# A change to a kernel

A Trainium2 kernel in Tile. Each change is traced through the code before it is run; then its result is given, and at the end why.

## The inputs

From the reference program:

~~~python
D_MODEL = 1024
BATCH = 1
SEQ = 512
DEPTH = 2
CHUNK = 64
Q_BLOCK = 128
N_MIXERS = 2
N_RET_LAYERS = (DEPTH + 1) // 2
N_DIFF_LAYERS = DEPTH // 2
MIX_WIDTH = D_MODEL
MEM_LEN = 256
MEM_HEADS = 4
MEM_HEAD_DIM = 64
MEM_WIDTH = MEM_HEADS * MEM_HEAD_DIM
MAIN_WIDTH = MIX_WIDTH - MEM_WIDTH
RET_HEADS = 6
RET_V_DIM = MAIN_WIDTH // RET_HEADS
RET_QK_DIM = RET_V_DIM // 2
DIFF_HEADS = 6
DIFF_HEAD_DIM = MAIN_WIDTH // (2 * DIFF_HEADS)
DIFF_V_DIM = 2 * DIFF_HEAD_DIM
IN_WIDTH = 3 * MAIN_WIDTH + MEM_WIDTH
FFN_DIM = -(-8 * D_MODEL // (3 * 256)) * 256
EPS = 1e-6
kernel_name = 'hybrid_retention_diffattn_block'
_drawn_inputs = setup_inputs
def setup_inputs(seed: int = 0) -> dict:
    key = jax.random.key(seed)
    ks = jax.random.split(key, 24)
    n = jax.random.normal
    f = jnp.float32
    def gain(k, shape):
        return 1.0 + 0.02 * n(k, shape, f)
    return {
        'x': n(ks[0], (BATCH, SEQ, D_MODEL), f),
        'mem': n(ks[1], (BATCH, MEM_LEN, D_MODEL), f),
        'attn_norm_w': gain(ks[2], (DEPTH, D_MODEL)),
        'w_in': n(ks[3], (DEPTH, D_MODEL, IN_WIDTH), f) * D_MODEL ** -0.5,
        'w_out': n(ks[4], (DEPTH, MIX_WIDTH, D_MODEL), f) * MIX_WIDTH ** -0.5,
        'mem_norm_w': gain(ks[5], (D_MODEL,)),
        'w_mem_kv': n(ks[6], (DEPTH, D_MODEL, 2 * MEM_WIDTH), f) * D_MODEL ** -0.5,
        'mem_q_norm_w': gain(ks[7], (DEPTH, MEM_HEAD_DIM)),
        'mem_k_norm_w': gain(ks[8], (DEPTH, MEM_HEAD_DIM)),
        'ret_gn_w': gain(ks[9], (N_RET_LAYERS, RET_HEADS, RET_V_DIM)),
        'diff_q_norm_w': gain(ks[10], (N_DIFF_LAYERS, DIFF_HEAD_DIM)),
        'diff_k_norm_w': gain(ks[11], (N_DIFF_LAYERS, DIFF_HEAD_DIM)),
        'diff_lambda_q1': 0.1 * n(ks[12], (N_DIFF_LAYERS, DIFF_HEAD_DIM), f),
        'diff_lambda_k1': 0.1 * n(ks[13], (N_DIFF_LAYERS, DIFF_HEAD_DIM), f),
        'diff_lambda_q2': 0.1 * n(ks[14], (N_DIFF_LAYERS, DIFF_HEAD_DIM), f),
        'diff_lambda_k2': 0.1 * n(ks[15], (N_DIFF_LAYERS, DIFF_HEAD_DIM), f),
        'diff_subln_w': gain(ks[16], (N_DIFF_LAYERS, DIFF_V_DIM)),
        'ffn_norm_w': gain(ks[17], (DEPTH, D_MODEL)),
        'w_gate_up': n(ks[18], (DEPTH, D_MODEL, 2 * FFN_DIM), f) * D_MODEL ** -0.5,
        'w_down': n(ks[19], (DEPTH, FFN_DIM, D_MODEL), f) * FFN_DIM ** -0.5,
    }
def setup_inputs(seed=0):
    import zlib
    import numpy as np
    out = dict(_drawn_inputs(seed))
    spreads = {}
    factors = {'mem_norm_w': 8.0,
     'mem_q_norm_w': 8.0,
     'mem_k_norm_w': 8.0,
     'ret_gn_w': 4.634,
     'diff_q_norm_w': 5.833,
     'diff_k_norm_w': 6.27,
     'diff_lambda_q2': 200.0,
     'diff_subln_w': 109.597,
     'ffn_norm_w': 2.803,
     'diff_lambda_q1': 2.959}
    for name, (base, spread) in spreads.items():
        noise = np.random.default_rng([zlib.crc32(name.encode()), seed]).standard_normal(out[name].shape)
        drawn = base * np.exp(spread * noise) if base else spread * noise
        out[name] = __import__('jax').numpy.asarray(drawn.astype(out[name].dtype))
    for name, factor in factors.items():
        out[name] = (out[name] * factor).astype(out[name].dtype)
    return out
~~~

## The kernel

This version passes the check below. Parts that the changes do not touch are left out, as marked.

~~~python
import heapq
import math
from contextlib import ExitStack
import numpy as np
import concourse.bass as bass
import concourse.tile as tile
from concourse import mybir
from concourse._compat import with_exitstack
from concourse.masks import make_identity
F32 = mybir.dt.float32
F32R = mybir.dt.float32r
AF = mybir.ActivationFunctionType
ALU = mybir.AluOpType
AX = mybir.AxisListType
P = 128
D = 1024
T = 512
M = 256
KT = D // P
TT = T // P
DEPTH = 2
H = 6
HM = 4
DH = 64
MAIN = 768
FFN = 2816
NF = FFN // P
EPS = 1e-6
LAM_INIT = 0.8 - 0.6 * math.exp(-0.3)
SUBS = ((0, 8), (8, 16), (16, 22))
CW = 1024
C_ATT, C_FFN, C_MEM = 0, 16, 32
C_MQ, C_MK, C_GN, C_DQ, C_DK, C_SUB, C_LAM = 40, 42, 44, 50, 51, 52, 53
NPAR = C_LAM + 4 * DH
def in_blocks(layer):
    r = lambda a, n: list(range(a, a + n))
    if layer == 0:
        out = [("v1", r(1280, 256) + r(2304, 256)), ("v0", r(768, 512))]
        for p in range(3):
            out += [(f"q{p}", r(p * P, P)), (f"k{p}", r(384 + p * P, P))]
        out += [(f"g{h}", r(1536 + h * P, P)) for h in range(H)]
    else:
        q0, q1, q2 = [(f"qk{p}", r(p * 256, 256) + r(768 + p * 256, 256)) for p in range(3)]
        v0, v1, qc = ("v0", r(1536, 512)), ("v1", r(2048, 256)), ("qc", r(2304, 256))
        out = [q0, v0, qc, q1, q2, v1]
    return out
KV_AT = (2, 0)
# ... lines 48 to 67 left out
SPECS = chunk_specs()
INDEX = {s[0]: i for i, s in enumerate(SPECS)}
DELAY = {("pe", "act"): 0.20, ("pe", "dve"): 0.20, ("act", "pe"): 0.23, ("act", "dve"): 0.14,
         ("act", "pool"): 0.17, ("dve", "pe"): 0.20, ("dve", "act"): 0.13, ("dve", "pool"): 0.16,
         ("pool", "pe"): 0.20, ("pool", "dve"): 0.06, ("pool", "act"): 0.08}
EARLY = 0.3
def region(ap):
    step = ap.ap[0][0]
    lo = ap.offset % step
    return ap.tensor.name, lo, lo + 1 + sum(s * (n - 1) for s, n in ap.ap[1:])
def free_size(ap):
    n = 1
    for d in ap.shape[1:]:
        n *= d
    return n
class Weave:
    def __init__(self):
        self.n, self.q = 0, []
        self.clock = {"pe": 0.0, "dve": 0.0, "act": 0.0, "pool": 0.0, "dma": 0.0}
        self.written = {}
        self.floor = self.last = self.cur = 0.0
    @property
    def t(self):
        return self.clock["pe"]
    def add(self, gen, delay=0.0):
        heapq.heappush(self.q, (self.t + delay, self.n, gen))
        self.n += 1
    def run(self, engine, us, outs, ins):
        start = max(self.clock[engine], self.floor)
        for ap in ins + outs:
# ... lines 98 to 106 left out
        self.last = end
        self.cur = max(self.cur, end + 0.2)
    def backlog(self):
        return max(self.clock["dve"], self.clock["act"]) - self.t
    def step(self):
        due, _, gen = heapq.heappop(self.q)
        self.clock["pe"] = max(self.t, due - EARLY)
        self.cur = 0.0
        try:
            delay = next(gen)
        except StopIteration:
            return
        due = max(self.t, self.cur) if delay is None else self.t + delay
        heapq.heappush(self.q, (due, self.n, gen))
        self.n += 1
    def pump(self):
        while self.q and self.q[0][0] <= self.t + EARLY:
            self.step()
    def until(self, cond):
        for _ in range(100000):
            if cond():
                return
            self.step()
        raise RuntimeError("the side streams wait for each other")
class Engine:
    def __init__(self, weave, name, engine):
        self.weave, self.name, self.engine = weave, name, engine
    def __getattr__(self, op):
        call = getattr(self.engine, op)
        def go(out, *args, **kw):
            named = [v for k, v in kw.items() if isinstance(v, bass.AP) and k != "accum_out"]
            ins = [v for v in args if isinstance(v, bass.AP)] + named
            outs = [out] + [v for k, v in kw.items() if k == "accum_out"]
            n = free_size(ins[0] if op == "tensor_reduce" else out)
            if self.name == "pe":
                us = max(0.107, n * 0.000417) * (1 if ins[0].dtype == F32R or op == "transpose" else 4)
            elif self.name == "act":
                us = 0.09 + 0.00084 * n + 0.19 * ("accum_out" in kw)
            elif self.name == "pool":
                us = 0.3 + 0.165 * n if kw.get("op") == ALU.pow else 0.17 + 0.0021 * n
            elif self.name == "dma":
                us = n * P * 4 / 360e3
            else:
                us = 0.07 + 0.00104 * n + 0.06 * any(free_size(v) == 1 and n > 1 for v in ins[1:])
            if self.name == "dma":
                self.weave.clock["dma"] = max(self.weave.clock["dma"], self.weave.t)
            self.weave.run(self.name, us, outs, ins)
            return call(out, *args, **kw)
        return go
@with_exitstack
def body(ctx: ExitStack, tc: tile.TileContext, x_d, mem_d, w_d, par_d, dec_d, ali_d, out_d):
    nc = tc.nc
    const = ctx.enter_context(tc.tile_pool(name="const", bufs=1))
    sb = ctx.enter_context(tc.tile_pool(name="sb", bufs=1))
    ps = ctx.enter_context(tc.tile_pool(name="ps", bufs=1, space=bass.MemoryType.PSUM))
    W = Weave()
    V, A, G = Engine(W, "dve", nc.vector), Engine(W, "act", nc.scalar), Engine(W, "pool", nc.gpsimd)
    TE, DMA = Engine(W, "pe", nc.tensor), Engine(W, "dma", nc.sync)
    uid = [0]
    def nm(s):
        uid[0] += 1
        return f"{s}_{uid[0]}"
    def page(tag, shape, bufs, dt=F32):
        return sb.tile(shape, dt, tag=tag, name=nm(tag), bufs=bufs)
    CAP = {"wk": 12, "qk": 16, "zo": 6, "tab": 3, "ps": 8, "acc": 4, "o": 2}
    free = dict(CAP)
    banks = [0.0] * CAP["ps"]
    def need(tag, n, also=None):
        W.until(lambda: free[tag] >= n and (also is None or free[also] >= n))
        for z in (tag, also) if also else (tag,):
            free[z] -= n
    def take(**tags):
        while any(free[tag] < n for tag, n in tags.items()):
            yield 0.5
        for tag, n in tags.items():
            free[tag] -= n
    def give(tag, n):
        free[tag] += n
        if tag == "ps":
            for _ in range(n):
                heapq.heappush(banks, W.last)
    def wk(shape, dt=F32):
        return page("wk", shape, CAP["wk"] + 1, dt)
    def qk(shape, dt=F32R):
        return page("qk", shape, CAP["qk"], dt)
    def zo(shape, dt=F32):
        return page("zo", shape, CAP["zo"], dt)
    def tab(shape):
        return page("tab", shape, 3)
    def small(n):
        return page("sm", [P, n], 34)
    def bank():
        b = ps.tile([P, 512], F32, tag="ps", name=nm("ps"), bufs=CAP["ps"])
        W.written[region(b[:, :])[0]] = [(0, 512, heapq.heappop(banks), "dve")]
        return b
    def acc():
        need("ps", 1, "acc")
        return bank()
    def f(ap):
        return ap.bitcast(F32)
    ident = const.tile([P, P], F32, name="ident")
    make_identity(nc, ident)
    ones = const.tile([P, P], F32, name="ones")
    nc.vector.memset(ones, 1.0)
    mhalf = const.tile([P, 16], F32, name="mhalf")
    nc.vector.memset(mhalf, -0.5)
    mvH = const.tile([P, 2, HM, P], F32R, name="mvH")
    mvL = const.tile([P, 2, HM, P], F32R, name="mvL")
    nc.gpsimd.memset(f(mvH), 0.0)
    nc.gpsimd.memset(f(mvL), 0.0)
    mkH = const.tile([P, 2, M], F32R, name="mkH")
    mkL = const.tile([P, 2, M], F32R, name="mkL")
    xT = [const.tile([P, T], F32, name=f"xT{k}") for k in range(KT)]
    par = const.tile([P, NPAR], F32, name="par")
    der = const.tile([P, 8], F32, name="der")
    def col(c):
        return par[:, c:c + 1]
    def mm3(out, a, b, start, stop):
        (aH, aL), (bH, bL) = a, b
        TE.matmul(out, lhsT=aH, rhs=bH, start=start, stop=False)
        TE.matmul(out, lhsT=aH, rhs=bL, start=False, stop=False)
        TE.matmul(out, lhsT=aL, rhs=bH, start=False, stop=stop)
    def transpose(out, src):
        TE.transpose(out, src, ident)
    def split_h(dH, src, scale=None):
        if scale is None:
            A.activation(dH, src, AF.Copy)
        else:
            A.activation(dH, src, AF.Copy, scale=scale)
    def split_l(dH, dL, src, scale=None):
        if scale is None:
            V.tensor_tensor(dL, src, f(dH), op=ALU.subtract)
        else:
            V.scalar_tensor_tensor(dL, src, scale, f(dH), op0=ALU.mult, op1=ALU.subtract)
    def split(dH, dL, src, scale=None):
        split_h(dH, src, scale)
        split_l(dH, dL, src, scale)
    def split_later(*parts):
        for dH, _, *src in parts:
            split_h(dH, *src)
        yield
        for p in parts:
            split_l(*p)
    def power(dst, src, n):
        G.tensor_tensor(dst, src, mhalf[:, :n], op=ALU.pow)
    loaded, staged = {}, {}
    def stage_load(i):
        if i in loaded or i >= len(SPECS):
            return
        n = SPECS[i][4] * len(SPECS[i][5])
        raw = page("wr", [P, CW], 3)
        parts = 2 if i < 4 else 1
        cuts = [slice(j * n // parts, (j + 1) * n // parts) for j in range(parts)]
        for s in cuts:
            DMA.dma_start(raw[:, s], w_d[i][:, s])
        loaded[i] = raw, cuts, n
    def stage(i):
        if i in staged or i >= len(SPECS):
            return
        stage_load(i)
        raw, cuts, n = loaded[i]
        W.floor = W.t
        wH = page("wh", [P, CW], 3, F32R)
        wL = page("wl", [P, CW], 3, F32R)
        for s in cuts:
            split_h(wH[:, s], raw[:, s])
            if SPECS[i][0][0] == "in" and SPECS[i][0][1] == 1:
                G.tensor_tensor(wL[:, s], raw[:, s], f(wH[:, s]), op=ALU.subtract)
            else:
                split_l(wH[:, s], wL[:, s], raw[:, s])
        W.floor = 0.0
        staged[i] = [t[:, :n].rearrange("p (k n) -> p k n", k=SPECS[i][4]) for t in (wH, wL)]
    def chunk(*key, ahead=2):
        i = INDEX[key]
        for j in range(ahead + 1 if i > 3 else 1):
            stage(i + j)
        top = max(staged)
        for j in range(top + 1, top + 3):
            stage_load(j)
        return staged.pop(i)
    def xw_page():
        return page("xw", [P, T], 2 * KT, F32R)
    def add_square(sq_sum, s, first):
        if first:
            A.activation(sq_sum, s, AF.Square)
        else:
            sq = tab([P, T])[:, :sq_sum.shape[1]]
            A.activation(sq, s, AF.Square)
            G.tensor_tensor(sq_sum, sq_sum, sq, op=ALU.add)
    def sum_squares(srcs, ntok):
        sq_sum = tab([P, T])[:, :ntok]
        for k, s in enumerate(srcs):
            add_square(sq_sum, s, k == 0)
        return sq_sum
    class Norm:
        pass
    def token_norm(srcs, ntok, out, bc=False, sq_sum=None, after=lambda: None):
        n = ntok // P
        if sq_sum is None:
            yield from take(tab=2)
            sq_sum = sum_squares(srcs, ntok)
        give("tab", 1)
        after()
        yield
        yield from take(ps=1)
        pr = bank()
        for t in range(n):
            TE.matmul(pr[:, t:t + 1], lhsT=sq_sum[:, t * P:(t + 1) * P], rhs=ones[:, 0:1], start=True, stop=True)
        give("tab", 1)
        m, e, r = [page("r", [P, TT], 8)[:, :n] for _ in range(3)]
        V.tensor_scalar(m, pr[:, :n], 1.0 / D, EPS, op0=ALU.mult, op1=ALU.add)
        V.tensor_scalar(e, m, EPS, None, op0=ALU.mult)
        power(r, m, n)
        give("ps", 1)
        out.m, out.em, out.r = m, e, r
        if bc:
            yield from take(wk=1)
            diag = wk([P, T])
            for t in range(TT):
                V.tensor_scalar(diag[:, t * P:(t + 1) * P], ident, r[:, t:t + 1], None, op0=ALU.mult)
            yield
            yield from take(ps=1, tab=1)
            pb = bank()
            TE.matmul(pb, lhsT=ones, rhs=diag, start=True, stop=True)
            give("wk", 1)
            out.bc = tab([P, T])
            A.activation(out.bc, pb, AF.Copy)
            give("ps", 1)
    def norm_x(c, bc=False):
        xw = []
        for k in range(KT):
            h_, l_ = xw_page(), xw_page()
            split(h_, l_, xT[k], scale=col(c + k))
            xw.append((h_, l_))
        nrm = Norm()
        W.add(token_norm(xT, T, nrm, bc))
        W.pump()
        return xw, nrm
    def first_norm(c, nrm):
        xw, sq_sum = [], tab([P, T])
        free["tab"] -= 2
        def before(i):
            for k in (2 * i, 2 * i + 1):
                h_, l_ = xw_page(), xw_page()
                split(h_, l_, xT[k], scale=col(c + k))
                xw.append((h_, l_))
            for k in (2 * i, 2 * i + 1):
                add_square(sq_sum, xT[k], k == 0)
            if i == 3:
                W.add(token_norm(None, T, nrm, sq_sum=sq_sum))
        return xw, before
    def tok_block(layer, name, xw, evac, before=lambda i: None):
        accs = []
        for i in range(4):
            before(i)
            wH, wL = chunk("in", layer, name, i)
            for t in range(TT):
                ts = slice(t * P, (t + 1) * P)
                if i == 0:
                    accs.append(acc())
                for kk in range(2):
                    k = 2 * i + kk
                    mm3(accs[t], (xw[k][0][:, ts], xw[k][1][:, ts]), (wH[:, kk, :], wL[:, kk, :]), k == 0, k == KT - 1)
                if i == 3:
                    evac(t, accs[t])
                W.pump()
    def tok_block_half(layer, name, xw, evac):
        ws = [chunk("in", layer, name, i, ahead=2 - i) for i in range(2)]
        for t in range(TT):
            a = acc()
            ts = slice(t * P, (t + 1) * P)
            for k in range(KT):
                w = ws[k // 4]
                mm3(a[:, :256], (xw[k][0][:, ts], xw[k][1][:, ts]), (w[0][:, k % 4, :], w[1][:, k % 4, :]), k == 0, k == KT - 1)
                if k == KT - 1:
                    evac(t, a[:, :256])
                if k % 4 == 3:
                    W.pump()
    def feat_tile(a, w, acts, first=True, last=True):
        for i, (k, act) in enumerate(acts):
            mm3(a, (w[0][:, k, :], w[1][:, k, :]), act, first and i == 0, last and i == len(acts) - 1)
            W.pump()
    def group_norm(src, em, groups, dst):
        n = groups * DH
        sq = wk([P, n])
        A.activation(sq, src, AF.Square)
        ms = small(groups)
        V.tensor_reduce(ms, sq.rearrange("p (g d) -> p g d", d=DH), axis=AX.X, op=ALU.add)
        mt, q = small(groups), small(groups)
        V.tensor_scalar(mt, ms, 1.0 / DH, em, op0=ALU.mult, op1=ALU.add)
        power(q, mt, groups)
        yield
        V.tensor_tensor(dst.rearrange("p (g d) -> p g d", d=DH), src.rearrange("p (g d) -> p g d", d=DH),
                                q.unsqueeze(2).to_broadcast([P, groups, DH]), op=ALU.mult)
    def head_norm(z, po, em):
        sq = wk([P, TT, P])
        A.activation(sq, po.rearrange("p (t e) -> p t e", t=TT), AF.Square)
        ms, mt, q = small(TT), small(TT), small(TT)
        V.tensor_reduce(ms, sq, axis=AX.X, op=ALU.add)
        V.scalar_tensor_tensor(mt, ms, 1.0 / P, em, op0=ALU.mult, op1=ALU.add)
        power(q, mt, TT)
        yield
        V.tensor_tensor(z, po.rearrange("p (t e) -> p t e", t=TT), q.unsqueeze(2).to_broadcast([P, TT, P]), op=ALU.mult)
    def mem_load(layer):
        if layer == 0:
            free["qk"] -= 8
            hs, ls = [[qk([P, 2, M]) for _ in range(4)] for _ in range(2)]
        else:
            hs, ls = [[page("v", [P, 3, M], 8, F32R) for _ in range(3)] for _ in range(2)]
        raws = [zo([P, 2, M]) for _ in range(4)]
        free["zo"] -= 4
        n = 2 if layer == 0 else 3
        wm = [(hs[k // n][:, k % n, :], ls[k // n][:, k % n, :]) for k in range(KT)]
        srcs = [raws[k // 2][:, k % 2, :] for k in range(KT)]
        def load(kp):
            DMA.dma_start(raws[kp], mem_d[kp])
        def prepare(kp):
            for k in (2 * kp, 2 * kp + 1):
                split(*wm[k], srcs[k], scale=col(C_MEM + k))
        return wm, srcs, load, prepare
    def mem_kv(layer, mem, before=lambda i: None):
        wm, srcs, load, prepare = mem
        need("ps", 2, "o")
        accs = [bank() for _ in range(2)]
        for i in range(4):
            before(i)
            wH, wL = chunk("kv", layer, i)
            for m in range(2):
                ms = slice(m * P, (m + 1) * P)
                for kk in range(2):
                    k = 2 * i + kk
                    mm3(accs[m], (wm[k][0][:, ms], wm[k][1][:, ms]), (wH[:, kk, :], wL[:, kk, :]), k == 0, k == KT - 1)
                    W.pump()
        if layer == 0:
            give("qk", 8)
        mem_norm = Norm()
        W.add(mem_side(layer, accs, srcs, mem_norm), 1.0)
        return mem_norm
    def mem_side(layer, accs, srcs, nrm):
        for m in range(2):
            for par_ in range(2):
                src = accs[m][:, 256:512].rearrange("p (a b d) -> p a b d", a=2, b=2)[:, :, par_, :]
                o = slice(par_ * DH, (par_ + 1) * DH)
                dH, dL = [z[:, m].rearrange("p (a b) d -> p a b d", b=2)[:, :, par_, o] for z in (mvH, mvL)]
                split(dH, dL, src)
        yield from token_norm(srcs, M, nrm, after=lambda: give("zo", 4))
        yield from take(wk=2)
        mkn = []
        for m in range(2):
            mkn.append(wk([P, 256]))
            yield from group_norm(accs[m][:, :256], nrm.em[:, m:m + 1], 4, mkn[m])
        give("ps", 2)
        give("o", 2)
        yield
        for m in range(2):
            yield from take(ps=1)
            pt = bank()
            for hp in range(2):
                transpose(pt[:, hp * P:(hp + 1) * P], mkn[m][:, hp * P:(hp + 1) * P])
            ms = slice(m * P, (m + 1) * P)
            split(mkH[:, :, ms], mkL[:, :, ms], pt[:, :256].rearrange("p (a b) -> p a b", a=2), scale=col(C_MK + layer))
            give("ps", 1)
            yield
        give("wk", 2)
        nrm.done = True
    def qc_evac(layer, t, a, nrm, qcs):
        while not hasattr(nrm, "r"):
            yield 1.0
        yield from take(wk=1)
        qn = wk([P, 256])
        yield from group_norm(a, nrm.em[:, t:t + 1], 4, qn)
        give("ps", 1)
        give("acc", 1)
        yield
        yield from take(ps=1)
        pt = bank()
        for hp in range(2):
            transpose(pt[:, hp * P:(hp + 1) * P], qn[:, hp * P:(hp + 1) * P])
        ts = slice(t * P, (t + 1) * P)
        yield from split_later((qcs[0][:, :, ts], qcs[1][:, :, ts], pt[:, :256].rearrange("p (a b) -> p a b", a=2),
                                der[:, layer:layer + 1]))
        give("wk", 1)
        give("ps", 1)
        qcs[2].append(t)
    def qc_pages():
        return page("qc", [P, 2, T], 2, F32R), page("qc", [P, 2, T], 2, F32R), []
    def mem_attention(qcs, mem_norm, opage, done, pages):
        while len(qcs[2]) < TT or not hasattr(mem_norm, "done"):
            yield 1.0
        yield
        for hp in range(2):
            yield from take(ps=1, o=1)
            po = bank()
            for par_ in range(2):
                rows = slice(par_ * DH, (par_ + 1) * DH)
                hm = 2 * hp + par_
                yield from take(wk=6)
                pts = [wk([P, 2, M]) for _ in range(2)]
                sums, rs = small(4), small(4)
                yield from take(ps=2)
                scs = [bank(), bank()]
                for t in range(TT):
                    mm3(scs[t // 2][:, t % 2 * M:(t % 2 + 1) * M], (qcs[0][rows, hp, t * P:(t + 1) * P], qcs[1][rows, hp, t * P:(t + 1) * P]),
                        (mkH[rows, hp, :], mkL[rows, hp, :]), True, True)
                for tp in range(2):
                    mn = small(2)
                    V.tensor_reduce(mn, scs[tp].rearrange("p (a m) -> p a m", a=2), axis=AX.X, op=ALU.min)
                    for u in range(2):
                        A.activation(pts[tp][:, u, :], scs[tp][:, u * M:(u + 1) * M], AF.Exp, bias=mn[:, u:u + 1],
                                     scale=-1.0, accum_out=sums[:, 2 * tp + u:2 * tp + u + 1])
                give("ps", 2)
                yield
                V.reciprocal(rs, sums)
                for t in range(TT):
                    p_ = pts[t // 2][:, t % 2, :]
                    V.tensor_scalar(p_, p_, rs[:, t:t + 1], None, op0=ALU.mult)
                yield
                parts = []
                for m in range(2):
                    yield from take(ps=1)
                    tb = bank()
                    for t in range(TT):
                        transpose(tb[:, t * P:(t + 1) * P], pts[t // 2][:, t % 2, m * P:(m + 1) * P])
                    pH, pL = wk([P, T], F32R), wk([P, T], F32R)
                    yield from split_later((pH, pL, tb, mem_norm.r[:, m:m + 1]))
                    give("ps", 1)
                    parts.append((pH, pL))
                    yield
                for m in range(2):
                    mm3(po, (mvH[:, m, hm, :], mvL[:, m, hm, :]), parts[m], par_ == 0 and m == 0, par_ == 1 and m == 1)
                give("wk", 6)
            yield from pages()
            oH, oL = opage(), opage()
            yield from split_later((oH, oL, po))
            give("ps", 1)
            give("o", 1)
            done.append((oH, oL))
    def transpose_head(z):
        tb = bank()
        for t in range(TT):
            transpose(tb[:, t * P:(t + 1) * P], z[:, t, :])
        return tb
    def retention_layer(layer, xw, nrm, mem, before):
        vt = [(page("v", [P, MAIN], 8, F32R), page("v", [P, MAIN], 8, F32R)) for _ in range(TT)]
        qcs = qc_pages()
        oT, om, sg = {}, [], {}
        r2 = page("r", [P, TT], 8)
        def evac_v1(t, a):
            split(vt[t][0][:, 512:], vt[t][1][:, 512:], a[:, :256])
            W.add(qc_evac(layer, t, a[:, 256:512], nrm, qcs))
        tok_block(layer, "v1", xw, evac_v1, before)
        for i in range(4):
            mem[2](i)
        def evac_v0(t, a):
            split(vt[t][0][:, :512], vt[t][1][:, :512], a)
            give("ps", 1)
            give("acc", 1)
        tok_block(layer, "v0", xw, evac_v0)
        mem_norm = mem_kv(layer, mem, mem[3])
        W.until(lambda: hasattr(nrm, "r"))
        V.tensor_tensor(r2, nrm.r, nrm.r, op=ALU.mult)
        diag = wk([P, T])
        for t in range(TT):
            V.tensor_scalar(diag[:, t * P:(t + 1) * P], ident, nrm.r[:, t:t + 1], None, op0=ALU.mult)
        need("ps", 1)
        pb = bank()
        TE.matmul(pb, lhsT=ones, rhs=diag, start=True, stop=True)
        give("ps", 1)
        need("tab", 1)
        rb = tab([P, T])
        A.activation(rb, pb, AF.Copy)
        pairs = set()
        def qk_proj(p):
            res = []
            for c in "qk":
                a = acc()
                feat_tile(a, chunk("in", layer, f"{c}{p}", 0), list(enumerate(xw)))
                W.until(lambda: free["qk"] >= 7)
                need("qk", 2)
                pairs.add(f"{c}{p}")
                h_, l_ = qk([P, T]), qk([P, T])
                split(h_, l_, a)
                give("ps", 1)
                give("acc", 1)
                res.append((h_, l_))
            return res
        def attend(h, qh, kh):
# ... lines 594 to 650 left out
            y = sg[h]
            V.scalar_tensor_tensor(y, tb, col(C_GN + h), y, op0=ALU.mult, op1=ALU.mult)
            give("ps", 1)
            oH, oL = qk([P, T]), qk([P, T])
            yield from split_later((oH, oL, y))
            oT[h] = (oH, oL)
            give("zo", 1)
            give("wk", 1)
        started = [0]
        def out_pages():
            while free["qk"] < (2 if started[0] == H else 7 if "k2" in pairs else 11):
                yield 0.5
            yield from take(qk=2)
        def lane(p, qh, kh):
            for h in (2 * p, 2 * p + 1):
                while started[0] < h or W.backlog() > 4.0:
                    yield 0.5
                W.add(attend(h, qh, kh))
                yield 1.0
        W.add(mem_attention(qcs, mem_norm, lambda: qk([P, T]), om, out_pages))
        for p in range(3):
            qh, kh = qk_proj(p)
            W.add(lane(p, qh, kh), 2.0)
        for h in range(H):
            a = acc()
            feat_tile(a, chunk("in", layer, f"g{h}", 0), list(enumerate(xw)))
            W.until(lambda: free["wk"] >= 6)
            need("wk", 1)
            y = wk([P, T])
            V.tensor_tensor(y, a, rb, op=ALU.mult)
            give("ps", 1)
            give("acc", 1)
            A.activation(y, y, AF.Silu)
            sg[h] = y
        return oT, om
    def diff_layer(layer, xw, nrm, mem_norm):
        lam, subw, dqn = der[:, 2:3], der[:, 3:4], der[:, 4:5]
        vt = [(page("v", [P, MAIN], 8, F32R), page("v", [P, MAIN], 8, F32R)) for _ in range(TT)]
        qcs = qc_pages()
        oT, om = {}, []
        vready = [set(), set()]
        def evac_v0(t, a):
            W.until(lambda: hasattr(nrm, "r"))
            split(vt[t][0][:, :512], vt[t][1][:, :512], a, scale=nrm.r[:, t:t + 1])
            give("ps", 1)
            give("acc", 1)
            vready[0].add(t)
        def evac_v1(t, a):
            W.until(lambda: hasattr(nrm, "r"))
            split(vt[t][0][:, 512:], vt[t][1][:, 512:], a, scale=nrm.r[:, t:t + 1])
            give("ps", 1)
            give("acc", 1)
            vready[1].add(t)
        def evac_qk(res, t, a, ready):
            while not hasattr(nrm, "r"):
                yield 0.5
            yield from take(wk=1)
# ... lines 708 to 722 left out
        def qk_proj(p):
            res, ready = [], []
            def evac(t, a):
                if t == 0:
                    need("qk", 8)
                    res.extend((qk([P, T]), qk([P, T])) for _ in range(4))
                W.add(evac_qk(res, t, a, ready))
            tok_block(layer, f"qk{p}", xw, evac)
            W.add(lane(p, res, ready))
# ... lines 732 to 828 left out
        def lane(p, res, ready):
            while len(ready) < TT or len(lanes) < p:
                yield 1.0
            yield
            for i in range(2):
                yield from take(tab=1)
                st = {"ali": tab([P, T]), "s0": page("s0", [P, TT], 6), "av": 0, "started": 0, "p": {}, "done": set(),
                      "pages": [[], []]}
                DMA.dma_start(st["ali"], ali_d[2 * p + i])
                for a in range(TT):
                    while free["wk"] < 6 + 2 * (a // 2) or st["started"] < a or W.backlog() > 4.0:
                        yield 0.5
                    if a == 0 and i == 0:
                        yield 3.0
                    if a != 1:
                        yield from take(wk=2)
                        st["pages"][a // 2] += [wk([P, T]) for _ in range(2)]
                    W.add(unit(2 * p + i, a, res[i], res[2 + i], st))
                    yield 0.5
            lanes.append(p)
        W.add(mem_attention(qcs, mem_norm, lambda: zo([P, T], F32R), om, lambda: take(zo=2)))
        for name, _ in in_blocks(layer):
            if name == "v0":
                tok_block(layer, name, xw, evac_v0)
            elif name == "v1":
                tok_block_half(layer, name, xw, evac_v1)
            elif name == "qc":
                tok_block_half(layer, name, xw, lambda t, a: W.add(qc_evac(layer, t, a, nrm, qcs)))
            else:
                qk_proj(int(name[2]))
        projected.append(True)
        return oT, om
    def add_x(d, a, last):
        V.tensor_tensor(xT[d], a, xT[d], op=ALU.add)
        give("ps", 1)
        give("acc", 1)
        if last:
            DMA.dma_start(out_d[d], xT[d])
    def out_proj(layer, oT, om, early):
        late = [h for h in range(H) if h not in early]
        def acts(heads):
            W.until(lambda: all(h in oT for h in heads))
            return [(h, oT[h]) for h in heads]
        def mems():
            W.until(lambda: len(om) == 2)
            return [(H + i, om[i]) for i in range(2)]
        ws, accs = [], []
        for d in range(3):
            ws.append(chunk("out", layer, d, ahead=2 - d))
            accs.append(acc())
            feat_tile(accs[d], ws[d], acts(early) + mems(), True, False)
        for d in range(3):
            feat_tile(accs[d], ws[d], acts(late), False, True)
            add_x(d, accs[d], False)
            stage(INDEX["out", layer, d] + 3)
        for d in range(3, KT):
            w = chunk("out", layer, d)
            a = acc()
            feat_tile(a, w, acts(early) + mems() + acts(late))
            add_x(d, a, False)
        free.update(CAP)
    def swiglu(accs, rb):
        gu = [wk([P, T]), wk([P, T])]
        for u in range(2):
            V.tensor_tensor(gu[u], accs[u], rb, op=ALU.mult)
            give("ps", 1)
            give("acc", 1)
        A.activation(gu[0], gu[0], AF.Silu)
        G.tensor_tensor(gu[1], gu[0], gu[1], op=ALU.mult)
        yH, yL = qk([P, T]), qk([P, T])
        split(yH, yL, gu[1])
        return yH, yL
    def ffn(layer):
        xw, nrm = norm_x(C_FFN + 8 * layer, True)
        for s, (f0, f1) in enumerate(SUBS):
            ys, pending = [], []
            for f_ in range(f0, f1):
                accs = [acc(), acc()]
                for u in range(2):
                    feat_tile(accs[u], chunk("gu", layer, f_, u), list(enumerate(xw)))
                pending.append(accs)
                if not hasattr(nrm, "bc") and len(pending) < 2:
                    continue
                W.until(lambda: hasattr(nrm, "bc"))
                ys += [swiglu(accs, nrm.bc) for accs in pending]
                pending = []
            for d in range(KT):
                a = acc()
                feat_tile(a, chunk("down", layer, s, d), list(enumerate(ys)))
                add_x(d, a, layer == DEPTH - 1 and s == len(SUBS) - 1)
    warm = small(1)
    A.activation(warm, ones[:, 0:1], AF.Exp)
    nc.scalar.dma_start(par, par_d)
    need("ps", 1)
    pw = bank()
    for _ in range(10):
        TE.matmul(pw[:, :P], lhsT=ones, rhs=ones, start=True, stop=True)
    give("ps", 1)
    for i in range(4):
        for k in (2 * i, 2 * i + 1):
            DMA.dma_start(xT[k], x_d[k])
        if i < 3:
            stage_load(i)
# ... lines 932 to 934 left out
    V.tensor_tensor(prod.rearrange("p (a d) -> p a d", a=2), lv[:, :, 0, :], lv[:, :, 1, :], op=ALU.mult)
    V.tensor_reduce(lsum, prod.rearrange("p (a d) -> p a d", a=2), axis=AX.X, op=ALU.add)
    A.activation(lexp, lsum, AF.Exp)
    V.tensor_scalar(der[:, 0:2], par[:, C_MQ:C_MQ + 2], -(DH ** -0.5), None, op0=ALU.mult)
    V.tensor_tensor(der[:, 2:3], lexp[:, 1:2], lexp[:, 0:1], op=ALU.subtract)
    V.tensor_scalar(der[:, 2:3], der[:, 2:3], -LAM_INIT, None, op0=ALU.add)
    V.tensor_scalar(der[:, 3:4], col(C_SUB), 1.0 - LAM_INIT, None, op0=ALU.mult)
    V.tensor_scalar(der[:, 4:5], col(C_DQ), -(DH ** -0.5), None, op0=ALU.mult)
    nrm = Norm()
    xw, before = first_norm(C_ATT, nrm)
    out_proj(0, *retention_layer(0, xw, nrm, mem_load(0), before), [0, 1, 2, 3])
    ffn(0)
    mem1 = mem_load(1)
    for i in range(4):
        mem1[2](i)
        mem1[3](i)
    mem_norm = mem_kv(1, mem1)
    xw, nrm = norm_x(C_ATT + 8)
    out_proj(1, *diff_layer(1, xw, nrm, mem_norm), [0, 1, 2, 3])
    ffn(1)
def tables():
    p = np.arange(P)[:, None]
    c = np.arange(T)[None, :]
    dec = np.zeros((H, P, T), np.float32)
    ali = np.zeros((H, P, T), np.float32)
    for h in range(H):
        g = np.log(1.0 - 2.0 ** (-5.0 - h))
        d = np.exp(g * np.abs(c - p)) * 0.125
        dec[h] = np.where((p >= 64) & (c < 64), 0.0, d).astype(np.float32)
        slope = np.float32(2.0 ** (-8.0 * (h + 1) / H))
        b = slope * np.abs(p + 384 - c).astype(np.float32)
        ali[h] = np.where((p < 64) & (c >= 448), np.float32(1.0e38), b)
    return dec, ali
def lay_out(inp):
    x = np.ascontiguousarray(inp["x"][0].T).reshape(KT, P, T)
    mem = np.ascontiguousarray(inp["mem"][0].T.reshape(4, 2, P, M).transpose(0, 2, 1, 3))
    w = np.zeros((len(SPECS), P, CW), np.float32)
    for i, (_, name, l, row, kk, cols) in enumerate(SPECS):
        a = inp[name][l][row:row + kk * P][:, cols]
# ... lines 974 to 976 left out
    for l in range(DEPTH):
        par[:, C_ATT + 8 * l:C_ATT + 8 * l + 8] = inp["attn_norm_w"][l].reshape(KT, P).T
        par[:, C_FFN + 8 * l:C_FFN + 8 * l + 8] = inp["ffn_norm_w"][l].reshape(KT, P).T
        par[:, C_MQ + l] = np.tile(inp["mem_q_norm_w"][l], 2)
        par[:, C_MK + l] = np.tile(inp["mem_k_norm_w"][l], 2)
    par[:, C_MEM:C_MEM + 8] = inp["mem_norm_w"].reshape(KT, P).T
    par[:, C_GN:C_GN + H] = inp["ret_gn_w"][0].T
    par[:, C_DQ] = np.tile(inp["diff_q_norm_w"][0], 2)
    par[:, C_DK] = np.tile(inp["diff_k_norm_w"][0], 2)
# ... lines 986 to 989 left out
def kernel(**inputs):
# ... lines 991 to 996 left out
    aps = [nc.dram_tensor(k, a.shape, F32, kind="ExternalInput").ap() for k, a in arrays.items()]
    out = nc.dram_tensor("out_t", (KT, P, T), F32, kind="ExternalOutput").ap()
# ... lines 999 to 1004 left out
~~~

## The check

Each version is built for the chip and then run in the instruction-level simulator with its race detector on. The run must end, and the outputs must be finite and agree with the reference within bounds. A version can fail by a data race, a semaphore race, a deadlock, NaN or inf, wrong values, a read of memory that it has not written, or a refusal by the build. The simulator fills memory that was never written with NaN and refuses most reads of bytes that still belong to an earlier tile. Tile gives a tile its slot at its first write; tiles of one tag take their slots in the order in which the code first writes them, while other ready work may be reordered; a deadlock over slots is found when the kernel is built. The race detector takes semaphore waits and drains, with what follows from them, as order. Queue order serves between TensorE's matmuls and transposes, except in the row-tile case below; on another engine it does not order a compute instruction's write after an earlier compute instruction's read, whatever the distance. It also counts as data races, when nothing orders them, two engines on one PSUM bank and 32-partition quadrant, reads included; two matmuls from different row tiles of one tiling mode into one bank and quadrant; and two Pool instructions in which different Q7 cores both read or both write the same 16 partitions, the cores being counted from each operand's start partition. A wait on an engine's compute instruction covers its earlier compute instructions. Most reads of SBUF or PSUM bytes last written under another tensor's name are refused, padding included.

## Change 1, to the kernel above

~~~diff
--- before.py
+++ after.py
@@ -139,7 +139,7 @@
             outs = [out] + [v for k, v in kw.items() if k == "accum_out"]
             n = free_size(ins[0] if op == "tensor_reduce" else out)
             if self.name == "pe":
-                us = max(0.107, n * 0.000417) * (1 if ins[0].dtype == F32R or op == "transpose" else 4)
+                us = max(0.107, n * 0.000417 * (1 if op == "transpose" or kw["rhs"].dtype == F32R else 4))
             elif self.name == "act":
                 us = 0.09 + 0.00084 * n + 0.19 * ("accum_out" in kw)
             elif self.name == "pool":
@@ -194,7 +194,7 @@
     def tab(shape):
         return page("tab", shape, 3)
     def small(n):
-        return page("sm", [P, n], 34)
+        return page("sm", [P, n], 32)
     def bank():
         b = ps.tile([P, 512], F32, tag="ps", name=nm("ps"), bufs=CAP["ps"])
         W.written[region(b[:, :])[0]] = [(0, 512, heapq.heappop(banks), "dve")]
@@ -249,7 +249,7 @@
             split_l(*p)
     def power(dst, src, n):
         G.tensor_tensor(dst, src, mhalf[:, :n], op=ALU.pow)
-    loaded, staged = {}, {}
+    loaded, staged, done = {}, {}, {}
     def stage_load(i):
         if i in loaded or i >= len(SPECS):
             return
@@ -265,7 +265,7 @@
             return
         stage_load(i)
         raw, cuts, n = loaded[i]
-        W.floor = W.t
+        W.floor = done.get(i - 3, 0.0)
         wH = page("wh", [P, CW], 3, F32R)
         wL = page("wl", [P, CW], 3, F32R)
         for s in cuts:
@@ -278,6 +278,7 @@
         staged[i] = [t[:, :n].rearrange("p (k n) -> p k n", k=SPECS[i][4]) for t in (wH, wL)]
     def chunk(*key, ahead=2):
         i = INDEX[key]
+        done[i - 1] = W.t
         for j in range(ahead + 1 if i > 3 else 1):
             stage(i + j)
         top = max(staged)
@@ -313,7 +314,7 @@
         for t in range(n):
             TE.matmul(pr[:, t:t + 1], lhsT=sq_sum[:, t * P:(t + 1) * P], rhs=ones[:, 0:1], start=True, stop=True)
         give("tab", 1)
-        m, e, r = [page("r", [P, TT], 8)[:, :n] for _ in range(3)]
+        m, e, r = [page("r", [P, TT], 10)[:, :n] for _ in range(3)]
         V.tensor_scalar(m, pr[:, :n], 1.0 / D, EPS, op0=ALU.mult, op1=ALU.add)
         V.tensor_scalar(e, m, EPS, None, op0=ALU.mult)
         power(r, m, n)
@@ -332,29 +333,26 @@
             out.bc = tab([P, T])
             A.activation(out.bc, pb, AF.Copy)
             give("ps", 1)
-    def norm_x(c, bc=False):
-        xw = []
-        for k in range(KT):
+    class NormX:
+        def __init__(self, c, bc=False):
+            self.c, self.bc, self.xw, self.nrm, self.open = c, bc, [], Norm(), None
+        def low(self):
+            if self.open is not None:
+                split_l(*self.open)
+                self.open = None
+        def add(self, k):
+            if k == 0:
+                need("tab", 2)
+                self.sq_sum = tab([P, T])
+            self.low()
             h_, l_ = xw_page(), xw_page()
-            split(h_, l_, xT[k], scale=col(c + k))
-            xw.append((h_, l_))
-        nrm = Norm()
-        W.add(token_norm(xT, T, nrm, bc))
-        W.pump()
-        return xw, nrm
-    def first_norm(c, nrm):
-        xw, sq_sum = [], tab([P, T])
-        free["tab"] -= 2
-        def before(i):
-            for k in (2 * i, 2 * i + 1):
-                h_, l_ = xw_page(), xw_page()
-                split(h_, l_, xT[k], scale=col(c + k))
-                xw.append((h_, l_))
-            for k in (2 * i, 2 * i + 1):
-                add_square(sq_sum, xT[k], k == 0)
-            if i == 3:
-                W.add(token_norm(None, T, nrm, sq_sum=sq_sum))
-        return xw, before
+            self.xw.append((h_, l_))
+            self.open = h_, l_, xT[k], col(self.c + k)
+            split_h(h_, xT[k], col(self.c + k))
+            add_square(self.sq_sum, xT[k], k == 0)
+            if k == KT - 1:
+                self.low()
+                W.add(token_norm(None, T, self.nrm, self.bc, self.sq_sum))
     def tok_block(layer, name, xw, evac, before=lambda i: None):
         accs = []
         for i in range(4):
@@ -424,7 +422,7 @@
             for k in (2 * kp, 2 * kp + 1):
                 split(*wm[k], srcs[k], scale=col(C_MEM + k))
         return wm, srcs, load, prepare
-    def mem_kv(layer, mem, before=lambda i: None):
+    def mem_kv(layer, mem, mem_norm, before=lambda i: None):
         wm, srcs, load, prepare = mem
         need("ps", 2, "o")
         accs = [bank() for _ in range(2)]
@@ -439,9 +437,7 @@
                     W.pump()
         if layer == 0:
             give("qk", 8)
-        mem_norm = Norm()
         W.add(mem_side(layer, accs, srcs, mem_norm), 1.0)
-        return mem_norm
     def mem_side(layer, accs, srcs, nrm):
         for m in range(2):
             for par_ in range(2):
@@ -449,7 +445,10 @@
                 o = slice(par_ * DH, (par_ + 1) * DH)
                 dH, dL = [z[:, m].rearrange("p (a b) d -> p a b d", b=2)[:, :, par_, o] for z in (mvH, mvL)]
                 split(dH, dL, src)
-        yield from token_norm(srcs, M, nrm, after=lambda: give("zo", 4))
+        if layer == 0:
+            yield from token_norm(srcs, M, nrm, after=lambda: give("zo", 4))
+        else:
+            give("zo", 4)
         yield from take(wk=2)
         mkn = []
         for m in range(2):
@@ -468,7 +467,7 @@
             give("ps", 1)
             yield
         give("wk", 2)
-        nrm.done = True
+        nrm.done = layer
     def qc_evac(layer, t, a, nrm, qcs):
         while not hasattr(nrm, "r"):
             yield 1.0
@@ -490,8 +489,8 @@
         qcs[2].append(t)
     def qc_pages():
         return page("qc", [P, 2, T], 2, F32R), page("qc", [P, 2, T], 2, F32R), []
-    def mem_attention(qcs, mem_norm, opage, done, pages):
-        while len(qcs[2]) < TT or not hasattr(mem_norm, "done"):
+    def mem_attention(layer, qcs, mem_norm, opage, done, pages):
+        while len(qcs[2]) < TT or getattr(mem_norm, "done", -1) != layer:
             yield 1.0
         yield
         for hp in range(2):
@@ -546,15 +545,16 @@
         for t in range(TT):
             transpose(tb[:, t * P:(t + 1) * P], z[:, t, :])
         return tb
-    def retention_layer(layer, xw, nrm, mem, before):
+    def retention_layer(layer, first, mem, mem_norm):
+        xw, nrm = first.xw, first.nrm
         vt = [(page("v", [P, MAIN], 8, F32R), page("v", [P, MAIN], 8, F32R)) for _ in range(TT)]
         qcs = qc_pages()
         oT, om, sg = {}, [], {}
-        r2 = page("r", [P, TT], 8)
+        r2 = page("r", [P, TT], 10)
         def evac_v1(t, a):
             split(vt[t][0][:, 512:], vt[t][1][:, 512:], a[:, :256])
             W.add(qc_evac(layer, t, a[:, 256:512], nrm, qcs))
-        tok_block(layer, "v1", xw, evac_v1, before)
+        tok_block(layer, "v1", xw, evac_v1, lambda i: [first.add(k) for k in (2 * i, 2 * i + 1)])
         for i in range(4):
             mem[2](i)
         def evac_v0(t, a):
@@ -562,7 +562,7 @@
             give("ps", 1)
             give("acc", 1)
         tok_block(layer, "v0", xw, evac_v0)
-        mem_norm = mem_kv(layer, mem, mem[3])
+        mem_kv(layer, mem, mem_norm, mem[3])
         W.until(lambda: hasattr(nrm, "r"))
         V.tensor_tensor(r2, nrm.r, nrm.r, op=ALU.mult)
         diag = wk([P, T])
@@ -667,7 +667,7 @@
                     yield 0.5
                 W.add(attend(h, qh, kh))
                 yield 1.0
-        W.add(mem_attention(qcs, mem_norm, lambda: qk([P, T]), om, out_pages))
+        W.add(mem_attention(layer, qcs, mem_norm, lambda: qk([P, T]), om, out_pages))
         for p in range(3):
             qh, kh = qk_proj(p)
             W.add(lane(p, qh, kh), 2.0)
@@ -682,6 +682,7 @@
             give("acc", 1)
             A.activation(y, y, AF.Silu)
             sg[h] = y
+        give("tab", 1)
         return oT, om
     def diff_layer(layer, xw, nrm, mem_norm):
         lam, subw, dqn = der[:, 2:3], der[:, 3:4], der[:, 4:5]
@@ -846,7 +847,7 @@
                     W.add(unit(2 * p + i, a, res[i], res[2 + i], st))
                     yield 0.5
             lanes.append(p)
-        W.add(mem_attention(qcs, mem_norm, lambda: zo([P, T], F32R), om, lambda: take(zo=2)))
+        W.add(mem_attention(layer, qcs, mem_norm, lambda: zo([P, T], F32R), om, lambda: take(zo=2)))
         for name, _ in in_blocks(layer):
             if name == "v0":
                 tok_block(layer, name, xw, evac_v0)
@@ -858,13 +859,11 @@
                 qk_proj(int(name[2]))
         projected.append(True)
         return oT, om
-    def add_x(d, a, last):
+    def add_x(d, a):
         V.tensor_tensor(xT[d], a, xT[d], op=ALU.add)
         give("ps", 1)
         give("acc", 1)
-        if last:
-            DMA.dma_start(out_d[d], xT[d])
-    def out_proj(layer, oT, om, early):
+    def out_proj(layer, oT, om, early, norm):
         late = [h for h in range(H) if h not in early]
         def acts(heads):
             W.until(lambda: all(h in oT for h in heads))
@@ -879,14 +878,21 @@
             feat_tile(accs[d], ws[d], acts(early) + mems(), True, False)
         for d in range(3):
             feat_tile(accs[d], ws[d], acts(late), False, True)
-            add_x(d, accs[d], False)
+            add_x(d, accs[d])
+            norm.add(d)
+            done[INDEX["out", layer, d]] = W.t
             stage(INDEX["out", layer, d] + 3)
         for d in range(3, KT):
             w = chunk("out", layer, d)
             a = acc()
             feat_tile(a, w, acts(early) + mems() + acts(late))
-            add_x(d, a, False)
-        free.update(CAP)
+            add_x(d, a)
+            if d < 6:
+                norm.add(d)
+        for tag in ("qk", "zo"):
+            free[tag] = CAP[tag]
+        for d in range(6, KT):
+            norm.add(d)
     def swiglu(accs, rb):
         gu = [wk([P, T]), wk([P, T])]
         for u in range(2):
@@ -898,8 +904,8 @@
         yH, yL = qk([P, T]), qk([P, T])
         split(yH, yL, gu[1])
         return yH, yL
-    def ffn(layer):
-        xw, nrm = norm_x(C_FFN + 8 * layer, True)
+    def ffn(layer, norm, finished):
+        xw, nrm = norm.xw, norm.nrm
         for s, (f0, f1) in enumerate(SUBS):
             ys, pending = [], []
             for f_ in range(f0, f1):
@@ -912,10 +918,14 @@
                 W.until(lambda: hasattr(nrm, "bc"))
                 ys += [swiglu(accs, nrm.bc) for accs in pending]
                 pending = []
+            if s == len(SUBS) - 1:
+                give("tab", 1)
             for d in range(KT):
                 a = acc()
                 feat_tile(a, chunk("down", layer, s, d), list(enumerate(ys)))
-                add_x(d, a, layer == DEPTH - 1 and s == len(SUBS) - 1)
+                add_x(d, a)
+                if s == len(SUBS) - 1:
+                    finished(d)
     warm = small(1)
     A.activation(warm, ones[:, 0:1], AF.Exp)
     nc.scalar.dma_start(par, par_d)
@@ -940,18 +950,24 @@
     V.tensor_scalar(der[:, 2:3], der[:, 2:3], -LAM_INIT, None, op0=ALU.add)
     V.tensor_scalar(der[:, 3:4], col(C_SUB), 1.0 - LAM_INIT, None, op0=ALU.mult)
     V.tensor_scalar(der[:, 4:5], col(C_DQ), -(DH ** -0.5), None, op0=ALU.mult)
-    nrm = Norm()
-    xw, before = first_norm(C_ATT, nrm)
-    out_proj(0, *retention_layer(0, xw, nrm, mem_load(0), before), [0, 1, 2, 3])
-    ffn(0)
-    mem1 = mem_load(1)
-    for i in range(4):
-        mem1[2](i)
-        mem1[3](i)
-    mem_norm = mem_kv(1, mem1)
-    xw, nrm = norm_x(C_ATT + 8)
-    out_proj(1, *diff_layer(1, xw, nrm, mem_norm), [0, 1, 2, 3])
-    ffn(1)
+    mem_norm = Norm()
+    norms = [NormX(c, bc) for c, bc in ((C_ATT, False), (C_FFN, True), (C_ATT + 8, False), (C_FFN + 8, True))]
+    outs = retention_layer(0, norms[0], mem_load(0), mem_norm)
+    out_proj(0, *outs, [0, 1, 2, 3], norms[1])
+    mem = []
+    def between(d):
+        norms[2].add(d)
+        if d == 0:
+            mem.extend(mem_load(1))
+            for i in range(4):
+                mem[2](i)
+        elif d < 5:
+            mem[3](d - 1)
+    ffn(0, norms[1], between)
+    mem_kv(1, mem, mem_norm)
+    outs = diff_layer(1, norms[2].xw, norms[2].nrm, mem_norm)
+    out_proj(1, *outs, [0, 1, 2, 3], norms[3])
+    ffn(1, norms[3], lambda d: DMA.dma_start(out_d[d], xT[d]))
 def tables():
     p = np.arange(P)[:, None]
     c = np.arange(T)[None, :]
~~~

### Trace

1. The diff, hunk by hunk.
 - `Engine`: the PE cost estimate takes the dtype from `kw["rhs"]`, not `ins[0]`.
 - `small`: tag "sm" goes from 34 to 32 slots.
 - `loaded, staged, done`; `stage`, `chunk`: `W.floor` comes from `done`, and `chunk` and `out_proj` fill it.
 - `token_norm`, `r2`: tag "r" goes from 8 to 10 slots.
 - `norm_x` and `first_norm` become `NormX`, with `add(k)` and `low()`. Touched: tags "xw" (16 slots) and "tab" (3).
 - `mem_kv`, `mem_side`, `mem_attention`: one `mem_norm` shared by both layers, `done` holds the layer, and the statistics of mem are computed only in layer 0.
 - `retention_layer`: takes `first`, calls `first.add` inside `tok_block`, and returns one "tab" at its end.
 - `add_x`, `out_proj`, `ffn`: the output DMA moves to a callback, norm adds are woven in, and `free.update(CAP)` shrinks to "qk" and "zo".
 - Main: four `NormX`, a `between` callback, and layer 1's mem load inside the last down loop of `ffn(0)`.

2. Cost model. Does every matmul have an `rhs` keyword? `mm3`, the `pr` matmul, both `pb` matmuls and the `pw` warm-up all write `rhs=...`. `transpose` is short-circuited by `op == "transpose"`. `ones` passed as `lhsT` already had to satisfy `isinstance(v, bass.AP)`, or `ins[0]` would have failed, so `.dtype` exists on it. `W.floor = done.get(i - 3, 0.0)` is a number either way. These lines move estimated times, and with them the order in which the side streams are stepped; the printed matmuls are unaffected in value.

3. Tag "r". First writes: 3 for the first norm, 3 for mem, 1 for `r2`, 3 for `norms[1]`. That is 10 for 10 slots. `norms[2]` adds 3, when the first norm's three and `r2` have had their last reads earlier in the code. `norms[3]` adds 3 more, when `mem_norm.em` and `mem_norm.r` have had their last readers in layer 1's `mem_side` and `mem_attention`, since `out_proj` waits for `len(om) == 2` before it adds. No tile waits on a later reader.

4. Tag "sm". `mem_attention` holds `sums`, `rs` and one `mn` per `tp`; each `group_norm` or `head_norm` holds three. The printed holders stay well under 32. The `attend`, `unit` and `evac_qk` lines are partly left out, so their share is not counted here.

5. "tab" accounting. `norms[0].add(0)` takes 2 of 3; `token_norm` gives 1 and then 1. `rb` takes 1, and the new `give("tab", 1)` after the g loop returns it, the last printed read of `rb` being `V.tensor_tensor(y, a, rb, op=ALU.mult)`. In `ffn` the `bc` tile takes 1 and is returned before the last down loop, after every `swiglu`. So `need("tab", 2)` in `norms[2].add(0)` finds 3. For `norms[1]` and `norms[3]` it depends on returns inside hidden lines.

6. Shared mem statistics. mem and `mem_norm_w` do not depend on the layer, so `em` and `r` are the same numbers for both. In layer 1 `mem_side` skips `token_norm`, and `nrm.em[:, m:m + 1]` was set in layer 0. `getattr(mem_norm, "done", -1) != layer` holds layer 1's attention until `nrm.done = 1`. `srcs` has no reader after `prepare`, so the earlier `give("zo", 4)` frees pages that are finished. `between` runs `mem_load` and four loads at d = 0 and `prepare(0..3)` at d = 1..4, all before `mem_kv(1, ...)`.

7. `NormX.add`, by hand. Each call does, in order: `self.low()`, two `xw_page()`, append of `(h_, l_)`, `self.open = h_, l_, xT[k], col(self.c + k)`, `split_h(h_, ...)`, and `add_square`. The only writer of `l_` is `split_l(*self.open)` in `low()`. `low()` runs at the next `add`, or at once when `k == KT - 1`. So after `add(0)` only h0 is written. After `add(1)`, h0, l0 and h1 are written, and l1 is still open. After `add(7)` everything is closed.

8. Who reads the low halves, and when? In `out_proj` the adds run 0..2, 3..5, 6, 7, and the readers are in the later `ffn`. In `between` the adds run 0..7 before `diff_layer`. Both are closed by `add(7)` before the first reader.

9. The first norm differs. `retention_layer` passes `lambda i: [first.add(k) for k in (2 * i, 2 * i + 1)]` as `before`, and `tok_block` calls `before(i)`, then `chunk`, then for kk = 0, 1 with k = 2i + kk:
 `mm3(accs[t], (xw[k][0][:, ts], xw[k][1][:, ts]), ...)`.
 Trip i = 0: adds 0 and 1. The matmuls for k = 0 read h0 and l0, both written. For k = 1, t = 0, the third matmul of `mm3`, `TE.matmul(out, lhsT=aL, rhs=bH, ...)`, reads l1 columns 0..127. No instruction has written l1.
 Trip i = 1: `add(2)` emits `split_l` for l1, after all four token blocks of trip 0 read it. l3 is open when k = 3 is multiplied.
 Trip i = 2: l5 is open in the same way.
 Trip i = 3: `add(7)` closes l7 before its read.

10. Is there another path that closes l1 first? `W.pump()` and `W.until` run only queued generators. The first queued one for this norm is `token_norm`, added at k = 7, and it never calls `low()`. `stage` and `chunk` touch only "wr", "wh" and "wl" pages. The removed `first_norm` called `split(h_, l_, ...)` whole for both k before returning, so the low half existed there; the new class has dropped that for this caller.

11. What the read meets. Dependencies follow the order in which the code writes the instructions, so the matmul on l1 gets no read-after-write edge to a `split_l` that comes later; that write becomes a write after the read. "xw" has 16 slots and these are its first 16 tiles, so no earlier tile's data lies in the slot either. The tile gets its slot only at its first write, which follows the read. The access is to a tile with no written bytes; if it got as far as execution, those bytes would be the fill of unwritten memory.

12. Remaining places. `add_x` writes `xT[d]` before `norm.add(d)` and before the output DMA, on the last sub-block only. "xw" pages of `norms[1]` reuse slots whose readers, layer 0's projections, are all earlier in the code. No further fault shows in the printed lines.

13. Weighing. The read of l1 (then l3 and l5) comes in the first projection block, ahead of any wrong number, and holds on every schedule because the write is later in the code. The open items in hidden lines (shares of "sm" and "tab") are only possible. The forecast is a failure by a read of memory not yet written. A NaN report, or a refusal while slots are assigned, is the less likely form of the same fault.

Verdict before the run: it reads memory that it has not written, or goes out of bounds (chance of passing: 3 in 100).

### Result

The version read memory that it had not written, or went out of bounds.

~~~text
RuntimeError: Attempt to read data for sbuf tensor xw_36_163 (id: 57) accessed memory that's uninitialized
~~~

## Trying a fix

Step 9 found it: `xw_36_163` belongs to tag "xw" and is likely l1, first read by the third matmul of `mm3` in trip 0. A repair must write l1, l3 and l5 before each trip's matmuls; closing in the `before` callback keeps the deferral elsewhere.

~~~diff
--- before.py
+++ after.py
@@ -555,5 +555,5 @@
             split(vt[t][0][:, 512:], vt[t][1][:, 512:], a[:, :256])
             W.add(qc_evac(layer, t, a[:, 256:512], nrm, qcs))
-        tok_block(layer, "v1", xw, evac_v1, lambda i: [first.add(k) for k in (2 * i, 2 * i + 1)])
+        tok_block(layer, "v1", xw, evac_v1, lambda i: [first.add(2 * i), first.add(2 * i + 1), first.low()])
         for i in range(4):
             mem[2](i)
~~~

Each `before(i)` now ends with both low halves written: l1, l3 and l5 by the added `first.low()`, l7 already by `add(7)`, where the extra call finds `open` at None. No page or count is added. The other `NormX` users close all pages before their readers. The remaining risk lies in what this fault hid: a data race or wrong values later in the run. Chance of passing: 85 in 100.

The patched version passed the check.

The run confirms that closing the pair in `before` ends the fault, and that no second fault hid behind it under this check; the patched version was not run on a chip. It cures: the missing writes now come before their matmuls. Deferral to the next page's `add` is given up for k = 1, 3 and 5 of `norms[0]` only, where it could not stand.

## Why change 1 failed

Tile tracks dependencies in the order of the code, so a read issued before its write has nothing to wait for. Before the change, `first_norm` called the whole `split(h_, l_, ...)` for both pages of a pair before `tok_block` multiplied with them, so no half could be left open.

A chip would be harmed as well: by the code's order the product uses whatever bytes lie there, and no error need be raised (not run).

The trace in hindsight. The forecast was right. Step 9 decided it by running trip 0; step 7 supplied the sole writer, and step 10 excluded the queued generators. Steps 4 and 5 left the shares of "sm" and "tab" in hidden lines open; the patched version keeps 32 slots and the same "tab" accounting, so those doubts are settled for the check. Step 11's account of slot timing is not shown by the message, which reports only an uninitialized access.

To carry over. When a whole write is split into an early half and a deferred half, check for every caller that the deferred half is issued before the first read, especially where a caller consumes items in groups and the flush comes only with the next item.
